# A change to a kernel

A Trainium2 kernel in raw Bass. Each change is traced through the code before it is run; then its result is given, and at the end why.

## The inputs

From the reference program:

~~~python
D_MODEL = 2048
BATCH = 1
SEQ = 256
DEPTH = 2
DEC_BATCH = 8
DEC_SEQ = 1
PAST_LEN = 2048
PAGE_SIZE = 128
N_EVEN = (DEPTH + 1) // 2
N_ODD = DEPTH // 2
EPS = 1e-6
NEG_INF = -1e30
A_HEADS = 16
A_KV_HEADS = 4
A_GROUP = A_HEADS // A_KV_HEADS
HEAD_DIM = 64
A_WIDTH = A_HEADS * HEAD_DIM
A_KV_WIDTH = A_KV_HEADS * HEAD_DIM
WINDOW = 128
SWA_BLOCK = 128
ROPE_THETA = 10000.0
CONV_DIM = D_MODEL // 2
CONV_W = 3
GLA_HEADS = 4
GLA_WIDTH = D_MODEL // 2
GLA_DV = GLA_WIDTH // GLA_HEADS
GLA_DK = GLA_DV // 2
GLA_K_WIDTH = GLA_HEADS * GLA_DK
GLA_RANK = 16
GLA_TAU = 16.0
GLA_CHUNK = 64
POOL_DIM = D_MODEL // 2
POOL_WINDOWS = (2, 4, 8, 16)
POOL_GROUPS = 4
POOL_GDIM = POOL_DIM // POOL_GROUPS
POOL_BUF = 15
D_FF = -(-8 * D_MODEL // (3 * 256)) * 256
EVEN_IN = A_WIDTH + 2 * A_KV_WIDTH + 3 * CONV_DIM
EVEN_OUT = A_WIDTH + CONV_DIM
ODD_IN = 2 * GLA_K_WIDTH + 2 * GLA_WIDTH + GLA_RANK + POOL_DIM
ODD_OUT = GLA_WIDTH + POOL_DIM
~~~

The reference program's inputs, by name, type and shape:

~~~text
x_prompt: float32 [1, 256, 2048]
x_sample: float32 [8, 1, 2048]
cache_swa_k: float32 [1, 8, 128, 4, 64]
cache_swa_v: float32 [1, 8, 128, 4, 64]
state_conv: float32 [1, 8, 2, 1024]
state_gla: float32 [1, 8, 4, 128, 256]
state_pool: float32 [1, 8, 15, 1024]
norm_mix: float32 [2, 2048]
norm_ffn: float32 [2, 2048]
w_in_even: float32 [1, 2048, 4608]
w_out_even: float32 [1, 2048, 2048]
q_norm: float32 [1, 64]
k_norm: float32 [1, 64]
attn_sinks: float32 [1, 16]
conv_w: float32 [1, 3, 1024]
w_in_odd: float32 [1, 2048, 4112]
w_out_odd: float32 [1, 2048, 2048]
w_alpha_up: float32 [1, 16, 512]
b_alpha: float32 [1, 512]
gla_out_norm: float32 [1, 256]
w_pool: float32 [1, 4, 256, 256]
pool_scale: float32 [1, 1024]
w_gate: float32 [2, 2048, 5632]
w_up: float32 [2, 2048, 5632]
w_down: float32 [2, 5632, 2048]
~~~

## The kernel

This version passes the check below. Parts that the changes do not touch are left out, as marked.

~~~python
from contextlib import ExitStack
import numpy as np
import concourse.bass as bass
from concourse import mybir
F32 = mybir.dt.float32
F32R = mybir.dt.float32r
BF16 = mybir.dt.bfloat16
I32 = mybir.dt.int32
ALU = mybir.AluOpType
ACT = mybir.ActivationFunctionType
AX = mybir.AxisListType.X
P = 128
D = 2048
TP, NB = 256, 8
T = TP + NB
KC = D // P
FF = 5632
FC = FF // P
HD, NH, NKV, GRP = 64, 16, 4, 4
PAST = 2048
EPS = 1e-6
GH, GDK, GDV = 4, 128, 256
CH = 64
NCH = TP // CH
# ... lines 25 to 28 left out
PAIR = 576
# ... lines 30 to 32 left out
ATT = 32
# ... lines 34 to 37 left out
DN_UNITS = FC // 2
# ... lines 39 to 49 left out
G_OUT_O = G_ODD + 9
G_FFN1 = G_OUT_O + 4
G_DN1 = G_FFN1 + 2 * GU_ITERS
V_MIX, V_FFN, V_CONV, V_PSC, V_BAL, V_GLA, V_Q, V_K = 0, 32, 64, 88, 96, 100, 102, 103
NVEC = 104
C_ID, C_BLK, C_ROT, C_TRI, C_CNT = 0, 128, 256, 384, 448
# ... lines 56 to 62 stand in the diff
OUT_O_ORDER = (4, 5, 6, 7, 0, 1, 2, 3)
ZR = 3072
ODD_COLS = (0, None, 512, 1024, 1536, 3088, 3600, 2048, 2560)
ODD_FIRST = (0, 8, 10, 18, 26, 34, 42, 50, 58)
def constants():
    c = np.zeros((P, C_ALL), np.float32)
    r = np.arange(P)
    c[:, C_ID:C_ID + P] = np.eye(P)
    c[:, C_BLK:C_BLK + P] = (r[:, None] // HD) == (r[None, :] // HD)
    half = HD // 2
    for m in range(P):
        if m % HD < half:
            c[m + half, C_ROT + m] = -1.0
        else:
            c[m - half, C_ROT + m] = 1.0
    inv = np.power(10000.0, -np.arange(half) / half).astype(np.float32)
    pos = np.concatenate([np.arange(TP), np.full(NB, PAST)]).astype(np.float32)
# ... lines 80 to 85 stand in the diff
    c[:, C_TRI:C_TRI + CH] = (r % CH)[:, None] <= np.arange(CH)[None, :]
    for k in (0, 32, 64):
        c[k:k + NB, C_ROW:C_ROW + NB] = np.eye(NB)
    for g, w in enumerate(WIN):
        c[:, C_CNT + 16 * g:C_CNT + 16 * g + 16] = np.float32(1.0) / np.minimum(w, np.arange(16) + 1).astype(np.float32)
    return c
def vectors(a):
    rows = [a[n].reshape(-1, P) for n in ("norm_mix", "norm_ffn", "conv_w", "pool_scale", "b_alpha", "gla_out_norm")]
    rows += [np.concatenate([a[n], a[n]], axis=1) for n in ("q_norm", "k_norm")]
    return np.ascontiguousarray(np.concatenate(rows, axis=0).T)
def decoder_step(nc, a, o):
# ... lines 97 to 100 left out
    with ctx:
        def sem(name):
            return ctx.enter_context(nc.semaphore(name))
        used = {}
        def put(name, shape, at, dt=F32):
            size = 1
            for s in shape[1:]:
                size *= s
            size *= 2 if dt == BF16 else 4
            used[name] = (at, at + size)
            return nc.alloc_sbuf_tensor_at(name, shape, dt, offset=at)
        def after(name):
            return (used[name][1] + 31) // 32 * 32
# ... lines 114 to 129 left out
        ones = put("ones", [P, P], after("seed"))
        cst = put("cst", [P, C_KEEP], after("ones"))
        vec = put("vec", [P, NVEC], after("cst"))
        eps = put("eps", [P, 1], after("vec"))
        small = put("small", [P, 64], after("eps"))
        small_a = put("small_a", [P, 1], after("small"))
        assert after("small_a") <= 229344, after("small_a")
        ident = cst[:, C_ID:C_ID + P]
        blk = cst[:, C_BLK:C_BLK + P]
        rot = cst[:, C_ROT:C_ROT + P]
        ya, yb = used["hh"][0], used["hl"][0]
        reg_a, end_a = ya + KC // 2 * PAIR * 4, used["hh"][1]
        reg_b, end_b = yb + KC // 2 * PAIR * 4, used["hl"][1]
        prob = put("prob", [P, 2, 4, 256], reg_b)
        vc = put("vc", [P, NB, 256], after("prob"))
        kcT = put("kcT", [P, 2 * NB, P], after("vc"))
        cst_e = put("cst_e", [P, C_ALL - C_KEEP], after("kcT"))
        qk = put("qk", [P, 10, T], reg_a)
        vF = put("vF", [P, 2, T], after("qk"))
        vT = put("vT", [P, 2, 256], after("vF"))
        pT = put("pT", [P, 2, 2, 512], after("vT"))
        conv_in = put("conv_in", [P, 4, 282], after("pT"))
        assert after("conv_in") <= end_a
# ... lines 153 to 167 stand in the diff
        oF_t = put("oF", [P, 4, PAIR], yb)
        oF = oF_t[:, :, 0:2 * T].rearrange("p a (b t) -> p a b t", b=2)
        qg = put("qg", [P, 4, T], reg_a)
        kg = put("kg", [P, 4, T], after("qg"))
        vf = put("vf", [P, 4, T], after("kg"))
        ext = put("ext", [P, 4, PB + TP], used["kg"][0])
        assert after("ext") <= after("vf")
# ... lines 175 to 179 left out
        qz = put("qz", [P, GH, NB * 2 * NB], after("zr"))
        pst = put("pst", [P, 8, P], after("qz"))
        assert after("pst") <= end_a, (after("pst"), end_a)
        dgo = put("dgo", [P, 2 * GH, P], after("ext"))
        assert after("dgo") <= after("vf")
        oT = [z.rearrange("p c t -> p (c t)")[:, 2 * GDV * (h % 2):2 * GDV * (h % 2 + 1)]
              for h, z in enumerate((ubuf[:, :, :], ubuf[:, :, :], sq4, sq4))]
        dS = put("dS", [CH + 2 * NB, GDV], reg_b)
        dgd = small[:, 16:32]
        osum, oroot, ovar = small[:, 32:41], small[:, 42:51], small[:, 52:61]
# ... lines 190 to 198 left out
        assert after("sqj") <= end_b, (after("sqj"), end_b)
        ps = ctx.enter_context(nc.psum_tensor("ps", [P, 8, 512], F32))
# ... lines 201 to 242 left out
        exp_done = sem("exp_done")
        pn_done = sem("pn_done")
        pt_done = sem("pt_done")
        pT_ok = sem("pT_ok")
        pv_done = sem("pv_done")
# ... lines 248 to 256 stand in the diff
        pTS_ps = sem("pTS_ps")
        pTS_ok = sem("pTS_ok")
        pvS = sem("pvS")
        prod_ok = sem("prod_ok")
        oS_ok = sem("oS_ok")
# ... lines 262 to 333 left out
        def split_hi(act, n, i=None, step=0, up=None):
# ... lines 335 to 345 left out
            for k, (dst, src) in enumerate(zip(pieces(whi, n, True), pieces(raw, n))):
                if n == 0 and k == 1:
                    act.wait_ge(raw_head, 16)
                ins = act.activation(dst, src, ACT.Copy)
            ins.then_inc(hi_done, 1)
        def split_lo(dve, n, i=None, step=0):
# ... lines 352 to 354 left out
            for dst, src, hi in zip(pieces(wlo, n, True), pieces(raw, n), pieces(whi, n, True)):
                ins = dve.tensor_tensor(dst, src, hi.bitcast(F32), ALU.subtract)
# ... lines 357 to 440 left out
        def _(pe):
            pe.wait_ge(ms_done, 2)
            for k in range(12):
                pe.matmul(ps[:, 7, 0:P], ones[:, :], ones[:, :], start=True, stop=True)
            def unit(n, yhi, ylo, k0, bank, first, last, i=None, step=0, taken=None, single=False):
# ... lines 446 to 448 left out
                def hi_part(t):
                    for m, r in enumerate((yhi, ylo)):
# ... lines 451 to 475 left out
            def norm_sum(m):
                pe.wait_ge(acc_sum, m + 1)
                if m == 0:
                    for k in range(2):
                        mm = pe.matmul(ps[:, k, T:T + T // 2], ones[:, :], acc4[:, 0, k * (T // 2):(k + 1) * (T // 2)], start=True, stop=True)
                else:
                    mm = pe.matmul(ps[:, 4, 0:T], ones[:, :], acc4[:, 0, :], start=True, stop=True)
                mm.then_inc(ss_done, 1)
            def qk_sum(q, n):
# ... lines 485 to 491 left out
                for t in range(n):
                    mm = pe.matmul(ps[:, qbank(q) + t, 0:T], blk, sq4[:, t, :], start=True, stop=True)
                mm.then_inc(qss, 1)
            def qk_rot(q, c0, n):
                pe.wait_ge(qnorm, q + 1)
                for t in range(n):
                    mm = pe.matmul(ps[:, qbank(q) + t, 0:T], rot, qk[:, c0 + t, :], start=True, stop=True)
                mm.then_inc(qrot, 1)
            def kv_T():
                pe.wait_ge(qk_ready, 3)
                pe.wait_ge(evac_g, G_EVEN + 3)
                for q in range(2):
                    for p in range(2):
                        mm = pe.transpose(ps[:, 4, (2 * q + p) * P:(2 * q + p + 1) * P], vF[:, p, q * P:(q + 1) * P], ident)
# ... lines 506 to 509 left out
            def scores(i):
# ... lines 511 to 514 left out
                for g in range(GRP):
                    for h in range(2):
                        rows = slice(HD * h, HD * (h + 1))
                        out = psf[:, (4 + 2 * h) * 512 + g * nk:(4 + 2 * h) * 512 + (g + 1) * nk]
                        mm = pe.matmul(out, qk[rows, 4 * p + g, q * P:(q + 1) * P], qk[rows, 8 + p, 0:nk], start=True, stop=True)
                mm.then_inc(sc_done, 1)
            def probs_T(i):
                q, p, nk = pair(i)
                pe.wait_ge(pn_done, 2 * i + 2)
                for h in range(2):
                    for kb in range(nk // P):
                        for g in range(GRP):
                            mm = pe.transpose(ps[:, 4 + 2 * h + kb, g * P:(g + 1) * P], prob[:, h, g, kb * P:(kb + 1) * P], ident)
                    mm.then_inc(pt_done, 1)
            def attend(i):
                q, p, nk = pair(i)
                pe.wait_ge(pT_ok, 2 * i + 2)
                for kb in range(nk // P):
                    for h in range(2):
                        kv = 2 * p + h
# ... lines 535 to 571 stand in the diff
                    pe.wait_ge(xl_done, j + 1)
                if g == 2 and j == 0:
                    pe.wait_ge(rot_read, 1)
                unit(U_EVEN + u, xh, xl, 2 * j, 4 if g == 1 else 0, j == 0, j == IN_UNITS - 1, single=True,
                     taken=(3 * g - 2, G_EVEN + g) if g > 2 and j == 0 else None)
                if u == 7:
                    norm_sum(0)
                for q, (c0, n) in enumerate(((0, 4), (4, 4), (8, 2))):
# ... lines 580 to 585 left out
                i, at = divmod(u - ATT, 8)
                if 0 <= i < 4 and at == 0:
                    scores(i)
                if 0 <= i < 4 and at == 5:
                    probs_T(i)
                if 0 <= i < 4 and at == 6:
# ... lines 592 to 603 stand in the diff
                        for j in range(IN_UNITS):
                            if j == 0:
                                pe.wait_ge(evac_g, at_turn(pe, i, 2, G - 1) if h == 0 else at_turn(pe, i, 2, G))
                            if h == 1 and j == 0 and not even:
                                pe.wait_ge(oc_ok, 2)
# ... lines 609 to 669 left out
            def k2_T():
                pe.wait_ge(k2_ok, 1)
                for h in range(GH):
                    cs = slice(h * P, (h + 1) * P)
                    for q in range(2):
                        pe.transpose(ps[:, 5 + q, cs], ubuf[:, h, q * P:(q + 1) * P], ident)
                    mm = pe.matmul(ps[0:NB, 7, cs], kg[:, h, TP:T], ident, start=True, stop=True)
                mm.then_inc(k2t_ps, 1)
            def v_T(half):
# ... lines 679 to 684 left out
                for t in range(4):
                    cs = slice(t * P, (t + 1) * P)
                    for q in range(2):
                        pe.transpose(ps[:, 5 + q, cs], vf[:, t, q * P:(q + 1) * P], ident)
                    mm = pe.matmul(ps[0:NB, 7, cs], vf[:, t, TP:T], ident, start=True, stop=True)
# ... lines 690 to 820 left out
        def _(act):
            steps = [0]
            def own(ins):
                steps[0] += 1
                ins.then_inc(ac, 1)
                act.wait_ge(ac, steps[0])
            act.dma_start(vec[:, :], a["vectors"]).then_inc(d_vec, 16)
            act.dma_start(raw[:, 0, 0:COLS], w_even[0:P, 0:COLS]).then_inc(raw_full[0], 16)
            def head_hi(p):
                act.wait_ge(d_x[p], 16)
                for c in (2 * p, 2 * p + 1):
                    ins = act.activation(xh[c], x[:, c, :], ACT.Copy, scale=vec[:, V_MIX + c:V_MIX + c + 1])
# ... lines 833 to 836 left out
            def norm_prep(m, g, taken, base):
                c0 = 4 * g
                act.wait_ge(evac_g, taken)
                for t in range(4):
                    ins = act.activation(xh[c0 + t], x[:, c0 + t, :], ACT.Copy, scale=vec[:, base + c0 + t:base + c0 + t + 1])
# ... lines 842 to 845 left out
            def inverse_root(r, v, sums, count):
                own(act.activation(r, sums, ACT.Ln, scale=1.0 / count, bias=eps[:, :]))
                act.activation(r, r, ACT.Exp, scale=-0.5)
                return act.activation(v, sums, ACT.Identity, scale=1.0 / count, bias=eps[:, :])
# ... lines 850 to 857 left out
            own(act.activation(small_a[:, :], eps[:, :], ACT.Ln))
# ... lines 859 to 865 left out
            def exps(i, h):
# ... lines 867 to 869 left out
                for g in range(GRP):
                    act.activation(prob[:, h, g, 0:nk], prob[:, h, g, 0:nk], ACT.Exp, scale=HD ** -0.5,
                                   bias=small[:, b + 4 + g:b + 5 + g], accum_out=small[:, b + 12 + g:b + 13 + g])
                act.activation(small[:, b + 16:b + 20], small[:, b + 8:b + 12], ACT.Exp).then_inc(exp_done, 1)
            def take_pT(i, h):
                nkb = pair(i)[2] // P
                act.wait_ge(pt_done, 2 * i + h + 1)
                if i:
                    act.wait_ge(pv_done, i)
                act.activation(pT[:, h, 0:nkb, :], ps[:, 4 + 2 * h:4 + 2 * h + nkb, :], ACT.Copy).then_inc(pT_ok, 1)
            def out_hi(i):
                q, p, nk = pair(i)
                act.wait_ge(pv_done, i + 1)
                act.activation(yh[:, 2 * p:2 * p + 2, :, q * P:(q + 1) * P],
                               ps[:, 4, :].rearrange("p (a b t) -> p a b t", a=2, b=2), ACT.Copy).then_inc(oh_done, 1)
            def conv_rows(h):
                act.wait_ge(conv_u, h + 1)
                act.dma_start(o_conv[:, 4 * h:4 * h + 4, :], conv_in[:, :, TP:282]).then_inc(d_ct, 16)
            for u in range(EVEN_GROUPS * IN_UNITS):
# ... lines 889 to 894 left out
                if u == 3:
                    act.dma_start(cst[:, :], a["consts"][:, 0:C_KEEP]).then_inc(d_cst, 16)
                    act.dma_start(cst_e[:, :], a["consts"][:, C_KEEP:C_ALL]).then_inc(d_cst, 16)
# ... lines 898 to 900 left out
                if u == 15:
                    act.dma_start(kcT[:, :, :], a["k_cache_T"]).then_inc(d_kc, 16)
                    act.dma_start(conv_st[:, :, :], a["conv_state_T"]).then_inc(d_even, 16)
                    act.dma_start(vc[:, :, :], a["cache_swa_v"][0].rearrange("b k h d -> k b (h d)")).then_inc(d_even, 16)
                if u == 8:
                    act.dma_start(sink_row[:, :], a["attn_sinks"].broadcast_to([P, NH])).then_inc(d_sink, 16)
# ... lines 907 to 913 stand in the diff
                if u == 20:
                    act.dma_start(o_vold, a["cache_swa_v"][0, :, 1:P]).then_inc(d_out, 16)
                for q, (c0, nq) in enumerate(((0, 4), (4, 4), (8, 2))):
                    if u == (9, 15, 23)[q]:
                        act.wait_ge(evac_g, G_EVEN + q + 1)
                        if q:
                            act.wait_ge(qnorm, q)
                        act.activation(sq4[:, 0:nq, :], qk[:, c0:c0 + nq, :], ACT.Square).then_inc(qsq, 1)
                    if u == (11, 17, 25)[q]:
                        act.wait_ge(qss, q + 1)
                        inverse_root(ubuf[:, 0:nq, :], sq4[:, 0:nq, :], ps[:, qbank(q):qbank(q) + nq, 0:T], HD).then_inc(qstd, 1)
                if u == 30:
                    act.wait_ge(kv_ps, 1)
                    act.activation(vT[:, :, :].rearrange("p q c -> p (q c)"), ps[:, 4, :], ACT.Copy).then_inc(kv_tok, 1)
                if u == 33:
                    act.wait_ge(qk_ready, 3)
                    act.wait_ge(evac_g, G_EVEN + 3)
                    act.dma_start(o_kv[:, 0, :, :], qk[:, 8:10, P:T]).then_inc(d_out, 16)
                    act.dma_start(o_kv[:, 1, :, :], vF[:, :, P:T]).then_inc(d_out, 16)
                for h in range(2):
                    if u == (52, 71)[h]:
                        act.wait_ge(conv_y, h + 1)
                        act.activation(yh[:, 4 + 2 * h:6 + 2 * h, :, :], by_two(gbuf[:, :, :]), ACT.Copy).then_inc(conv_h, 1)
                i, at = divmod(u - ATT, 8)
                if 0 <= i < 4 and at in (1, 2):
                    exps(i, at - 1)
                if 0 <= i < 4 and at == 5:
                    take_pT(i, 0)
                    take_pT(i, 1)
                if 0 <= i < 4 and at == 6:
# ... lines 944 to 960 stand in the diff
                if u == 70:
                    conv_rows(1)
            def out_proj(U, G, m, base, split_rows):
                for q in range(4):
                    for j in range(IN_UNITS):
# ... lines 966 to 968 left out
            def ffn(layer, U, G, m):
                def gate_up(i, peeled):
# ... lines 971 to 979 left out
                    act.activation(dst, by_two(ubuf[:, :, :]), ACT.Copy).then_inc(hh_done, 1)
# ... lines 981 to 990 left out
                for k in range(4 * DN_UNITS):
                    split_hi(act, U2 + k + AHEAD)
                    q, at = divmod(k, DN_UNITS)
                    if q and at == 2:
# ... lines 995 to 1015 left out
            def key_rows(b):
# ... lines 1017 to 1020 left out
                act.activation(kdiag[:, b % 2, :], k3[:, :].bitcast(F32), ACT.Copy, scale=cst[0:K3, C_ROW + b:C_ROW + b + 1]
                               ).then_inc(kdg, 1)
            def pool_rows(half):
                hs = slice(4 * half, 4 * half + 4)
                act.wait_ge(evac_g, G_ODD + 6 + half)
                act.dma_start(o_pp[:, hs, :], ext[:, :, TP:TP + PB]).then_inc(d_pt[0], 16)
                act.dma_start(o_ps[:, hs, :], pst[:, hs, :]).then_inc(d_pt[1], 16)
            for s in range(U_OUT_O - U_ODD):
# ... lines 1029 to 1031 left out
                if s == 11:
                    act.wait_ge(zb_ok, 1)
                    own(act.activation(sq4[:, :, :], acc4[:, :, :], ACT.Abs))
                if s == 12:
                    own(act.activation(sq4[:, :, :], sq4[:, :, :], ACT.Exp, scale=-1.0))
                    act.activation(sq4[:, :, :], sq4[:, :, :], ACT.Ln, bias=ones[:, 0:1]).then_inc(ln_ok, 1)
                if s == 15:
                    act.wait_ge(b_ok, 1)
                    act.activation(acc4[:, :, :], gbuf[:, :, :], ACT.Exp, scale=1.0 / 16)
                    act.activation(sq4[:, :, :], gbuf[:, :, :], ACT.Exp, scale=-1.0 / 16).then_inc(eb_ok, 1)
                if s == 18:
                    act.wait_ge(df_ok, 1)
                    act.activation(ubuf[:, :, 0:TP], ubuf[:, :, 0:TP], ACT.Exp, scale=1.0 / 16).then_inc(edf_ok, 1)
                if s == 21:
                    act.wait_ge(k2t_ps, 1)
                    act.activation(k2t[:, :, :], ps[:, 5:7, :], ACT.Copy)
                    act.wait_ge(pad3_ok, 1)
                    for k in (0, 32):
                        ins = act.activation(k3[k:k + NB, :], ps[0:NB, 7, :], ACT.Copy)
                    ins.then_inc(k2t_ok, 1)
                for half in range(2):
                    if s == 27 + 8 * half:
                        act.wait_ge(vt_ps, half + 1)
                        cs = slice(half * COLS, (half + 1) * COLS)
# ... lines 1056 to 1087 left out
                for half in range(2):
                    if s == 42 + 8 * half:
                        pool_rows(half)
                    if 44 + 8 * half <= s < 48 + 8 * half:
                        c = 4 * half + s - 44 - 8 * half
                        act.wait_ge(pm_ps, c + 1)
                        act.activation(hh_c[8 + c], ps[:, 4, 0:T], ACT.Copy,
                                       scale=vec[:, V_PSC + c:V_PSC + c + 1]).then_inc(pmh, 1)
                if s == 56:
                    act.wait_ge(so_ps, 16)
                    for k in range(2):
                        rows = slice(CH * k, CH * k + 2 * NB)
# ... lines 1100 to 1105 left out
                for half in range(2):
                    if s == (62, 65)[half]:
                        act.wait_ge(oc_ok, half + 1)
                        act.activation(yh[:, 2 * half:2 * half + 2, :, :], oF[:, 2 * half:2 * half + 2, :, :], ACT.Copy).then_inc(och, 1)
# ... lines 1110 to 1132 left out
        def _(dve):
            steps = [0]
            def own(ins):
                steps[0] += 1
                ins.then_inc(dv, 1)
                dve.wait_ge(dv, steps[0])
            def head_lo(p):
                dve.wait_ge(xh_done, p + 1)
                for c in (2 * p, 2 * p + 1):
                    ins = dve.scalar_tensor_tensor(xl[c], x[:, c, :], vec[:, V_MIX + c:V_MIX + c + 1], xh[c].bitcast(F32),
                                                   ALU.mult, ALU.subtract)
                ins.then_inc(xl_done, 1)
            def norm_rest(r, c0, base):
                dve.wait_ge(xh_done, r + 5)
                for c in range(c0, c0 + 4):
                    ins = dve.scalar_tensor_tensor(xl[c], x[:, c, :], vec[:, base + c:base + c + 1], xh[c].bitcast(F32),
                                                   ALU.mult, ALU.subtract)
                ins.then_inc(xl_done, 1)
            def sum_squares(m):
                dve.wait_ge(acc_done, 3 * m + 3)
                own(dve.tensor_tensor(acc4[:, 0:2, :], acc4[:, 0:2, :], acc4[:, 2:4, :], ALU.add))
                dve.tensor_tensor(acc4[:, 0, :], acc4[:, 0, :], acc4[:, 1, :], ALU.add).then_inc(acc_sum, 1)
            def add_head():
                dve.wait_ge(sq_done, 4)
                dve.tensor_tensor(gbuf[:, :, :], gbuf[:, :, :], ubuf[:, :, :], ALU.add).then_inc(acc_done, 1)
                dve.wait_ge(acc_done, 2)
                dve.tensor_tensor(acc4, acc4, gbuf[:, :, :], ALU.add).then_inc(acc_done, 1)
                sum_squares(0)
            def add_squares(m, g):
# ... lines 1162 to 1164 left out
                dve.tensor_tensor(acc4, acc4, sq4, ALU.add).then_inc(acc_done, 1)
                if g == 3:
                    sum_squares(m)
            def refine(r, v, scratch, out):
                own(dve.tensor_tensor(scratch, r, r, ALU.mult))
                own(dve.scalar_tensor_tensor(scratch, scratch, -0.5, v, ALU.mult, ALU.mult))
                return dve.scalar_tensor_tensor(out, scratch, 1.5, r, ALU.add, ALU.mult)
# ... lines 1172 to 1175 left out
            def take(G, dst, scale, tiles=4, done=None, bank=0):
                for t in range(tiles):
# ... lines 1178 to 1181 left out
                    ins = dve.tensor_tensor(dst(t), ps[:, bank + t, 0:T], scale, ALU.mult)
# ... lines 1183 to 1192 left out
            def row_max(i, h):
# ... lines 1194 to 1196 left out
                mask = cst_e[:, C_MASK - C_KEEP + 2 * P - nk:C_MASK - C_KEEP + 2 * P].unsqueeze(1).broadcast_to([P, GRP, nk])
                dve.wait_ge(sc_done, i + 1)
                if i:
                    dve.wait_ge(pt_done, 2 * i - 1 + h)
                own(dve.tensor_tensor(prob[:, h, :, 0:nk],
                                      psf[:, (4 + 2 * h) * 512:(4 + 2 * h) * 512 + 4 * nk].rearrange("p (g k) -> p g k", g=4),
                                      mask, ALU.add))
                own(dve.reduce_max(small[:, b:b + 4], prob[:, h, :, 0:nk], AX))
                own(dve.scalar_tensor_tensor(small[:, b + 4:b + 8], small[:, b:b + 4], -HD ** -0.5,
                                             nsink_row[:, 4 * kv:4 * kv + 4], ALU.mult, ALU.min))
                dve.tensor_tensor(small[:, b + 8:b + 12], small[:, b + 4:b + 8], sink_row[:, 4 * kv:4 * kv + 4],
                                  ALU.add).then_inc(negm_done, 1)
            def normalise(i, h):
# ... lines 1210 to 1212 left out
                own(dve.tensor_tensor(small[:, b + 12:b + 16], small[:, b + 12:b + 16], small[:, b + 16:b + 20], ALU.add))
                own(dve.reciprocal(small[:, b + 20:b + 24], small[:, b + 12:b + 16]))
                dve.tensor_tensor(prob[:, h, :, 0:nk], prob[:, h, :, 0:nk],
                                  small[:, b + 20:b + 24].unsqueeze(2).broadcast_to([P, GRP, nk]), ALU.mult).then_inc(pn_done, 1)
            def out_lo(i):
                q, p, nk = pair(i)
                dve.wait_ge(oh_done, i + 1)
                at = (slice(0, P), slice(2 * p, 2 * p + 2), slice(0, 2), slice(q * P, (q + 1) * P))
                dve.tensor_tensor(yl[at], ps[:, 4, :].rearrange("p (a b t) -> p a b t", a=2, b=2), yh[at].bitcast(F32),
                                  ALU.subtract).then_inc(o_done, 1)
            def conv(h, j):
                for t in range(4):
                    w = vec[:, V_CONV + 8 * j + 4 * h + t:V_CONV + 8 * j + 4 * h + t + 1]
                    for dst, src in ((gbuf[:, t, 0:TP], conv_in[:, t, j:j + TP]),
                                     (gbuf[:, t, TP:T], conv_in[:, t, 258 + NB * j:266 + NB * j])):
                        if j == 0:
                            ins = dve.tensor_scalar(dst, src, w, None, ALU.mult)
                        else:
                            ins = dve.scalar_tensor_tensor(dst, src, w, dst, ALU.mult, ALU.add)
                own(ins)
# ... lines 1233 to 1235 left out
            for u in range(EVEN_GROUPS * IN_UNITS):
# ... lines 1237 to 1248 left out
                if u == 8:
                    norm_factor(0)
                    take(G_EVEN, lambda t: qk[:, t, :], rstd[:, :], done=U_EVEN + IN_UNITS)
                if u == 16:
                    dve.wait_ge(d_sink, 16 * 5)
                    dve.wait_ge(d_vec, 16)
# ... lines 1255 to 1263 stand in the diff
                             bank=4 if g == 1 else 0)
                    elif g:
                        h, part = divmod(g - 3, 3)
                        if part == 0:
                            if h:
                                dve.wait_ge(conv_l, 1)
                            take(G_EVEN + g, lambda t: gbuf[:, t, :], rstd[:, :], done=done)
                        elif part == 1:
# ... lines 1272 to 1276 left out
                            dve.tensor_tensor(conv_in[:, :, 2:258], ubuf[:, :, 0:TP], gbuf[:, :, 0:TP], ALU.mult)
                            dve.tensor_tensor(conv_in[:, :, 274:282], ubuf[:, :, TP:T], gbuf[:, :, TP:T], ALU.mult)
# ... lines 1279 to 1291 left out
                for q, (c0, n) in enumerate(((0, 4), (4, 4), (8, 2))):
                    cs = slice(c0, c0 + n)
                    gain = vec[:, V_Q:V_Q + 1] if q < 2 else vec[:, V_K:V_K + 1]
                    if u == (11, 18, 26)[q]:
                        dve.wait_ge(qstd, q + 1)
                        own(refine(ubuf[:, 0:n, :], sq4[:, 0:n, :], gbuf[:, 0:n, :], ubuf[:, 0:n, :]))
                        dve.scalar_tensor_tensor(qk[:, cs, :], qk[:, cs, :], gain, ubuf[:, 0:n, :], ALU.mult, ALU.mult).then_inc(qnorm, 1)
                    if u == (14, 21, 29)[q]:
                        cos = cst_e[:, C_COS - C_KEEP:C_COS - C_KEEP + T].unsqueeze(1).broadcast_to([P, n, T])
                        sin = cst_e[:, C_SIN - C_KEEP:C_SIN - C_KEEP + T].unsqueeze(1).broadcast_to([P, n, T])
                        dve.wait_ge(qrot, q + 1)
                        dve.tensor_tensor(gbuf[:, 0:n, :], ps[:, qbank(q):qbank(q) + n, 0:T], sin, ALU.mult).then_inc(rot_read, 1)
                        own(dve.tensor_tensor(qk[:, cs, :], qk[:, cs, :], cos, ALU.mult))
                        dve.tensor_tensor(qk[:, cs, :], qk[:, cs, :], gbuf[:, 0:n, :], ALU.add).then_inc(qk_ready, 1)
                        dve.wait_ge(qk_ready, q + 1)
                i, at = divmod(u - ATT, 8)
                if 0 <= i < 4 and at in (0, 1):
                    row_max(i, at)
                if 0 <= i < 4 and at in (2, 3):
                    normalise(i, at - 2)
# ... lines 1312 to 1355 stand in the diff
                if u == 69:
                    dve.wait_ge(oh_done, 5)
                    dve.wait_ge(oS_ok, 1)
                    dve.tensor_tensor(yl[:, 0:4, :, TP:T], prod[:, :].rearrange("p (a c b) -> p a c b", a=4, c=2),
                                      yh[:, 0:4, :, TP:T].bitcast(F32), ALU.subtract).then_inc(o_done, 1)
            def residual(done, q):
                h = q % 2
                dve.wait_ge(units_done, done)
                dve.tensor_tensor(x[:, 4 * q:4 * q + 4, :], ps[:, 4 * h:4 * h + 4, 0:T], x[:, 4 * q:4 * q + 4, :],
                                  ALU.add).then_inc(evac_g, 1)
# ... lines 1366 to 1375 left out
            def ffn(layer, U, G, m):
                scale = rstd[:, :].unsqueeze(1).broadcast_to([P, 4, T])
                it = 11 * layer
                def gate_up(i, peeled):
                    for k in range(2 * IN_UNITS):
# ... lines 1381 to 1385 left out
                        if k == IN_UNITS - 1:
                            dve.wait_ge(units_done, at_turn(dve, i, 2 * IN_UNITS, U + IN_UNITS))
                            dve.tensor_tensor(gbuf[:, :, :], ps[:, 0:4, 0:T], scale, ALU.mult).then_inc(evac_g, 1)
                    dve.wait_ge(units_done, at_turn(dve, i, 2 * IN_UNITS, U + 2 * IN_UNITS))
                    dve.tensor_tensor(ubuf[:, :, :], ps[:, 4:8, 0:T], scale, ALU.mult).then_inc(evac_g, 1)
# ... lines 1391 to 1395 left out
                    at = slice(0, 2) if i is None else bass.ds(dve.snap(i * 2), 2)
                    dve.wait_ge(hh_done, at_turn(dve, i, 1, it + 1))
                    dve.tensor_tensor(hl[:, at, :, :], by_two(ubuf[:, :, :]), hh[:, at, :, :].bitcast(F32), ALU.subtract).then_inc(hid_done, 1)
# ... lines 1399 to 1405 left out
                for q in range(4):
# ... lines 1407 to 1412 left out
                    if q < 3:
                        dve.wait_ge(units_done, U2 + DN_UNITS * (q + 1))
                        dve.tensor_tensor(stage[:, :, :], ps[:, 4 * h:4 * h + 4, 0:T], x[:, 4 * q:4 * q + 4, :],
                                          ALU.add).then_inc(evac_g, 1)
                        continue
                    for t in range(4):
# ... lines 1419 to 1422 left out
                        dve.tensor_tensor(stage[:, t, :], ps[:, 4 + t, 0:T], x[:, 12 + t, :], ALU.add).then_inc(evac_y, 1)
# ... lines 1424 to 1426 left out
            group_end = {s0 + (IN_UNITS if c is not None else 2) - 1: q for q, (c, s0) in enumerate(zip(ODD_COLS, ODD_FIRST))}
            def gla_states(h):
# ... lines 1429 to 1432 left out
                own(dve.tensor_copy(st[:, h % 2, 0, :], ps[:, 5, 0:GDV]))
                for n in range(1, NCH):
                    ins = dve.scalar_tensor_tensor(st[:, h % 2, n, :], st[:, h % 2, n - 1, :],
                                                   acc4[:, h, CH * n + CH - 1:CH * n + CH],
                                                   ps[:, 5 + n % 2, (n // 2) * GDV:(n // 2 + 1) * GDV], ALU.mult, ALU.add)
                    if n < NCH - 1:
                        own(ins)
                ins.then_inc(st_ok, 1)
            def dec_state(q):
# ... lines 1442 to 1444 left out
                for k in range(2):
                    h = 2 * hp + k
                    ins = dve.scalar_tensor_tensor(sgl[:, q % 4, k, :], sgl[:, q % 4, k, :], acc4[:, h, TP + b:TP + b + 1],
                                                   ps[:, 5 + q % 2, k * GDV:(k + 1) * GDV], ALU.mult, ALU.add)
# ... lines 1449 to 1466 left out
            for s in range(U_OUT_O - U_ODD):
# ... lines 1468 to 1516 left out
                if s == 13:
                    dve.wait_ge(ln_ok, 1)
                    dve.wait_ge(zb_ok, 1)
                    own(dve.scalar_tensor_tensor(acc4[:, :, :], acc4[:, :, :], 0.0, sq4[:, :, :], ALU.min, ALU.subtract))
                if s == 14:
                    dve.wait_ge(d0_ok, 3)
                    flat = [z[:, :, :].rearrange("p h t -> p (h t)") for z in (gbuf, d0, acc4)]
                    dve.tensor_tensor_scan(flat[0], flat[1], flat[2], 0.0, ALU.mult, ALU.add).then_inc(b_ok, 1)
                if s == 17:
                    scale = GDK ** -0.5
# ... lines 1527 to 1529 left out
                    for hp in range(2):
                        ins = dve.tensor_scalar(qz[:, 2 * hp:2 * hp + 2, NB * hp:NB * hp + 120:2 * NB + 1], qg[:, 2 * hp:2 * hp + 2, TP:T],
                                                scale, None, ALU.mult)
                    own(ins)
                    dve.scalar_tensor_tensor(qg[:, :, :], qg[:, :, :], scale, acc4[:, :, :], ALU.mult, ALU.mult)
                    dve.tensor_tensor(sq4[:, :, :], kg[:, :, :], sq4[:, :, :], ALU.mult).then_inc(kd_ok, 1)
                if s == 18:
                    bb = gbuf[:, :, 0:TP].rearrange("p h (n t) -> p h n t", n=NCH)
                    dve.tensor_tensor(ubuf[:, :, 0:TP].rearrange("p h (n t) -> p h n t", n=NCH),
                                      bb[:, :, :, CH - 1:CH].broadcast_to([P, GH, NCH, CH]), bb, ALU.subtract).then_inc(df_ok, 1)
                if s == 19:
                    dve.wait_ge(edf_ok, 1)
                    dve.tensor_tensor(ubuf[:, :, 0:TP], kg[:, :, 0:TP], ubuf[:, :, 0:TP], ALU.mult).then_inc(k2_ok, 1)
                if s == 20:
                    dve.wait_ge(att_ps, 1)
                    dve.wait_ge(k2_ok, 1)
                    mask = cst[:, C_TRI:C_TRI + CH].bitcast(I32).unsqueeze(1).broadcast_to([P, 8, CH])
                    dve.copy_predicated(attS[:, :, :], mask, ps[:, 4, :].rearrange("p (q c) -> p q c", q=8)).then_inc(att_ok, 1)
                if s == 21:
                    dve.wait_ge(k2t_ok, 1)
                    dve.tensor_tensor(k3[64:K3, :], ps[0:NB, 7, :], k3[0:NB, :].bitcast(F32), ALU.subtract).then_inc(lo3_ok, 1)
                if s in (27, 35):
                    half = (s - 27) // 8
                    cs = slice(half * COLS, (half + 1) * COLS)
                    dve.wait_ge(vt_ok, half + 1)
                    dve.tensor_tensor(v3[32:32 + NB, cs], ps[0:NB, 7, :], v3[0:NB, cs].bitcast(F32), ALU.subtract).then_inc(lo3_ok, 1)
# ... lines 1556 to 1563 left out
                if s == 57:
                    dve.wait_ge(ostd, 1)
                    own(refine(oroot, ovar, osum, oroot))
                    for c in range(2 * GH):
                        dve.tensor_scalar(dgo[:, c, :], ident, oroot[:, c:c + 1], None, ALU.mult)
                    for r in (0, CH):
                        rows = slice(r, r + 2 * NB)
                        ins = dve.tensor_scalar(dgd[rows, :], ident[rows, rows], oroot[rows, 8:9], None, ALU.mult)
# ... lines 1572 to 1574 left out
                for half in range(2):
# ... lines 1576 to 1584 left out
                    hs = slice(2 * half, 2 * half + 2)
                    if s == (61, 65)[half]:
                        dve.wait_ge(sg_silu, half + 1)
                        dve.wait_ge(oss, half + 1)
                        for t in range(4):
                            ins = dve.scalar_tensor_tensor(oF[:, 2 * half + t // 2, t % 2, :], ps[:, 4 + t, 0:T],
# ... lines 1591 to 1599 left out
        def _(pool):
            steps = [0]
            def own(ins):
                steps[0] += 1
                ins.then_inc(pl, 1)
                pool.wait_ge(pl, steps[0])
            pool.memset(eps[:, :], EPS).then_inc(ms_done, 1)
# ... lines 1607 to 1612 stand in the diff
            pool.wait_ge(ms_done, 2)
            pool.memset(d0[:, :, 0:TP:CH], 0.0).then_inc(d0_ok, 2)
            pool.memset(d0[:, :, TP:T], 0.0).then_inc(d0_ok, 1)
            def window_sums(g):
                w, cp = WIN[g], 2 * (g % 2)
                pool.wait_ge(evac_g, G_ODD + 6 + g // 2)
# ... lines 1619 to 1622 left out
                src = ext[:, cp:cp + 2, 0:PB + TP]
                k, n, lvl = 1, PB + TP, 0
                while k < w:
                    n -= k
                    dst = tree[:, lvl, :, 0:n]
                    ins = pool.tensor_tensor(dst, src[:, :, 0:n], src[:, :, k:k + n], ALU.add)
                    k *= 2
                    if k < w:
                        own(ins)
# ... lines 1632 to 1641 left out
_OUTS = [(P, KC, T), (P, 2, 2, T - P), (NB, P - 1, NKV, HD), (NB, P - 1, NKV, HD), (P, 8, 26), (1, 1, GH, GDK, GDV),
         (1, NB, GH, GDK, GDV), (P, 8, PB), (P, 8, P)]
def chunked(rows):
    n = rows.shape[-1] // P
    return np.ascontiguousarray(np.moveaxis(rows.reshape(rows.shape[:-1] + (n, P)), (-1, -2), (0, 1)))
def unchunked(t):
    return np.ascontiguousarray(np.moveaxis(t, (0, 1), (-1, -2)).reshape(t.shape[2:] + (t.shape[0] * t.shape[1],)))
def kernel(**inputs):
# ... lines 1650 to 1656 left out
    arrays["k_cache_T"] = np.ascontiguousarray(given["cache_swa_k"][0].reshape(NB, P, 2, P).transpose(3, 0, 2, 1).reshape(P, 2 * NB, P))
# ... lines 1658 to 1661 left out
    o = [nc.dram_tensor(f"out_{i}", s, F32, kind="ExternalOutput").ap() for i, s in enumerate(_OUTS)]
# ... lines 1663 to 1666 left out
    kv = [unchunked(kv[:, i]).reshape(T - P, NKV, HD) for i in range(2)]
# ... lines 1668 to 1670 left out
    pst = unchunked(pst.reshape(P, 8, NB, 16))
    return (y[None, :TP], y[TP:, None], prompt[0], prompt[1], conv[None, None, :2], gp, unchunked(pp)[None, None],
            sample[0], sample[1], conv[None, 10:].reshape(1, 2, NB, 1024).transpose(0, 2, 1, 3), gs, pst[None, :, 1:])
~~~

## The check

Each version is built for the chip and then run in the instruction-level simulator with its race detector on. The run must end, and the outputs must be finite and agree with the reference within bounds. A version can fail by a data race, a semaphore race, a deadlock, NaN or inf, wrong values, a read of memory that it has not written, or a refusal by the build. The simulator fills memory that was never written with NaN and refuses most reads of bytes that still belong to an earlier tile.

## Change 1, to the kernel above

~~~diff
--- before.py
+++ after.py
@@ -56,7 +56,8 @@
 C_ROW = C_CNT + 4 * 16
 C_KEEP = C_ROW + NB
 C_COS, C_SIN, C_MASK = C_KEEP, C_KEEP + T, C_KEEP + 2 * T
-C_ALL = C_MASK + 2 * P
+C_HALF = C_MASK + 2 * P
+C_ALL = C_HALF + P
 K3 = 72
 OUT_E_ORDER = (4, 5, 6, 0, 1, 2, 3, 7)
 ATTN_UNITS = (3, 4, 5, 6)
@@ -80,6 +81,7 @@
     ang = (pos[None, :] * inv[r % half][:, None]).astype(np.float32)
     c[:, C_COS:C_COS + T] = np.cos(ang)
     c[:, C_SIN:C_SIN + T] = np.sin(ang)
+    c[:, C_HALF:C_HALF + P] = (r[:, None] // 32 % 2) == (r[None, :] // HD)
     k = np.arange(P)
     c[:, C_MASK:C_MASK + P] = np.where(k[None, :] >= r[:, None], 0.0, -1e30)
     c[:, C_MASK + P:C_MASK + 2 * P] = np.where(k[None, :] <= r[:, None], 0.0, -1e30)
@@ -153,15 +155,20 @@
         conv_st = put("conv_st", [P, 8, 16], after("cst_e"))
         sT = put("sT", [P, P], after("conv_st"))
         pS = put("pS", [P, 132], after("sT"))
-        pTS = put("pTS", [P, 192], after("pS"))
+        pTS = put("pTS", [P, HD], after("pS"))
         prod = put("prod", [P, 64], after("pTS"))
         dg = put("dg", [P, 64], after("prod"))
         sink_row = put("sink_row", [P, 16], after("dg"))
         sink_col = put("sink_col", [P, 1], after("sink_row"))
         nsink_row = put("nsink_row", [P, 16], after("sink_col"))
         nsink_col = put("nsink_col", [P, 1], after("nsink_row"))
-        qd = put("qd", [P, 2, NB, 2, 4], after("nsink_col"))
-        assert after("qd") <= end_b, (after("qd"), end_b)
+        assert after("nsink_col") <= end_b, (after("nsink_col"), end_b)
+        qd = put("qd", [P, 2, NB * (HD + 1)], used["prob"][0])
+        prod2 = put("prod2", [P, 2, HD], after("qd"))
+        assert after("prod2") <= after("prob")
+        pd = put("pd", [P, 2, NB * (HD + 1)], used["pT"][0])
+        assert after("pd") <= after("pT")
+        by_half = cst_e[:, C_HALF - C_KEEP:C_HALF - C_KEEP + P]
         yh, yl = hh, hl
         hh_c, hl_c = ([z[:, c // 2, c % 2, :] for c in range(FC)] for z in (hh, hl))
         vtok = put("vtok", [P, 2, 1024], ya)
@@ -248,9 +255,12 @@
         oh_done = sem("oh_done")
         o_done = sem("o_done")
         qd_ok = sem("qd_ok")
+        qd_zero = sem("qd_zero")
+        pd_zero = sem("pd_zero")
+        pd_ok = sem("pd_ok")
+        oR_ok = sem("oR_ok")
+        oR_T = sem("oR_T")
         sS_done = sem("sS_done")
-        sT_ok = sem("sT_ok")
-        sR_done = sem("sR_done")
         nS_done = sem("nS_done")
         eS_done = sem("eS_done")
         pS_ok = sem("pS_ok")
@@ -535,37 +545,33 @@
                         mm = pe.matmul(ps[HD * h:HD * (h + 1), 4, :], vT[:, kb, kv * HD:(kv + 1) * HD], pT[:, h, kb, :],
                                        start=kb == 0, stop=kb == nk // P - 1)
                 mm.then_inc(pv_done, 1)
-            def by_bc(flat):
-                return flat.rearrange("p (r c b) -> p r c b", r=2, c=8)
             def dec_scores():
                 pe.wait_ge(o_done, 4)
                 pe.wait_ge(d_kc, 16)
                 pe.wait_ge(qd_ok, 1)
+                pe.wait_ge(prod_ok, 1)
+                for b in range(NB):
+                    for p in range(2):
+                        pe.matmul(ps[HD * p:HD * (p + 1), 4, 0:P], qd[:, p, b * HD:(b + 1) * HD], kcT[:, 2 * b + p, :],
+                                  start=b == 0, stop=b == NB - 1)
                 for p in range(2):
-                    for b in range(NB):
-                        mm = pe.matmul(by_bc(ps[:, 4, 0:P])[:, :, 4 * p:4 * p + 4, b], kcT[:, 2 * b + p, :], qd[:, p, b, :, :],
-                                       start=True, stop=True)
+                    mm = pe.matmul(ps[HD * p:HD * (p + 1), 4, P:P + 1], prod2[:, p, :], ones[:, 0:1], start=True, stop=True)
                 mm.then_inc(sS_done, 1)
-            def dec_rows():
-                pe.wait_ge(sT_ok, 1)
-                pe.wait_ge(prod_ok, 1)
-                pe.transpose(ps[:, 5, 0:P], sT[:, :], ident)
-                for r in (0, HD):
-                    mm = pe.matmul(ps[r:r + HD, 5, P:P + 1], prod[r:r + HD, :], ones[r:r + HD, 0:1], start=True, stop=True)
-                mm.then_inc(sR_done, 1)
             def dec_probs_T():
                 pe.wait_ge(pS_ok, 1)
                 pe.transpose(ps[:, 6, 0:P], pS[:, 0:P], ident)
-                pe.matmul(ps[:, 6, P:P + HD], blk, dg[:, :], start=True, stop=True).then_inc(pTS_ps, 1)
+                pe.matmul(ps[:, 5, P:P + HD], by_half, dg[:, :], start=True, stop=True).then_inc(pTS_ps, 1)
             def dec_attend():
-                pe.wait_ge(pTS_ok, 1)
+                pe.wait_ge(pd_ok, 1)
                 pe.wait_ge(d_even, 16 * 2)
-                for p in range(2):
-                    for b in range(NB):
-                        c = (p * NB + b) * 8
-                        mm = pe.matmul(ps[:, 7, c:c + 8].rearrange("p (r c) -> p r c", r=2), vc[:, b, p * P:(p + 1) * P],
-                                       by_bc(pTS[:, 0:P])[:, :, 4 * p:4 * p + 4, b], start=True, stop=True)
+                for b in range(NB):
+                    for p in range(2):
+                        mm = pe.matmul(ps[HD * p:HD * (p + 1), 7, 0:P], pd[:, p, b * HD:(b + 1) * HD], vc[:, b, p * P:(p + 1) * P],
+                                       start=b == 0, stop=b == NB - 1)
                 mm.then_inc(pvS, 1)
+            def dec_out_T():
+                pe.wait_ge(oR_ok, 1)
+                pe.transpose(ps[:, 5, 0:P], sT[:, :], ident).then_inc(oR_T, 1)
             for u in range(EVEN_GROUPS * IN_UNITS):
                 g, j = divmod(u, IN_UNITS)
                 if g == 0:
@@ -592,12 +598,12 @@
                     attend(i)
                 if u == 64:
                     dec_scores()
-                if u == 65:
-                    dec_rows()
+                if u == 66:
+                    dec_probs_T()
                 if u == 67:
-                    dec_probs_T()
+                    dec_attend()
                 if u == 68:
-                    dec_attend()
+                    dec_out_T()
             def out_proj(U, G, order, tiles, even):
                 with pe.Fori(0, 2, 1) as i:
                     for h in range(2):
@@ -907,7 +913,7 @@
                 if u in (10, 11, 12, 13):
                     r, p = divmod(u - 10, 2)
                     src = a["attn_sinks"][0, 8 * p + 4 * r:8 * p + 4 * r + 4].unsqueeze(1).unsqueeze(2)
-                    at = HD * r + 32 * p
+                    at = HD * p + 32 * r
                     act.dma_start(sink_col[at:at + 32, :], src.broadcast_to([4, NB, 1])).then_inc(d_sink, 16)
                 if u == 18:
                     act.dma_start(o_kold, a["cache_swa_k"][0, :, 1:P]).then_inc(d_out, 16)
@@ -944,17 +950,17 @@
                     out_hi(i)
                 if u == 41:
                     conv_rows(0)
-                if u == 64:
-                    act.wait_ge(sS_done, 1)
-                    act.activation(sT[:, :], ps[:, 4, 0:P], ACT.Copy).then_inc(sT_ok, 1)
                 if u == 65:
                     act.wait_ge(nS_done, 1)
-                    act.activation(pS[:, 0:P + 1], ps[:, 5, 0:P + 1], ACT.Exp, scale=HD ** -0.5,
+                    act.activation(pS[:, 0:P + 1], ps[:, 4, 0:P + 1], ACT.Exp, scale=HD ** -0.5,
                                    bias=small[:, 49:50], accum_out=small[:, 51:52])
                     act.activation(small[:, 52:53], small[:, 50:51], ACT.Exp).then_inc(eS_done, 1)
+                if u == 66:
+                    act.wait_ge(pTS_ps, 1)
+                    act.activation(pTS[:, :], ps[:, 5, P:P + HD], ACT.Copy).then_inc(pTS_ok, 1)
                 if u == 67:
-                    act.wait_ge(pTS_ps, 1)
-                    act.activation(pTS[:, :], ps[:, 6, 0:192], ACT.Copy).then_inc(pTS_ok, 1)
+                    act.wait_ge(pvS, 1)
+                    act.activation(sT[:, :], ps[:, 7, 0:P], ACT.Copy).then_inc(oR_ok, 1)
                 if u == 69:
                     act.wait_ge(oS_ok, 1)
                     act.activation(yh[:, 0:4, :, TP:T], prod[:, :].rearrange("p (a c b) -> p a c b", a=4, c=2), ACT.Copy).then_inc(oh_done, 1)
@@ -1255,9 +1261,9 @@
                     dve.wait_ge(d_cst, 32)
                     dve.tensor_scalar(nsink_row[:, :], sink_row[:, :], -1.0, None, ALU.mult)
                     dve.tensor_scalar(nsink_col[:, :], sink_col[:, :], -1.0, None, ALU.mult)
-                    dve.tensor_tensor(dg[:, :], ident[:, 0:HD], ident[:, HD:P], ALU.add)
+                    halves = ident.rearrange("p (a r k) -> p a r k", a=2, r=2)
+                    dve.tensor_tensor(dg[:, :].rearrange("p (a k) -> p a k", a=2), halves[:, :, 0, :], halves[:, :, 1, :], ALU.add)
                     own(dve.memset(conv_in[:, :, 0:2], 0.0))
-                    own(dve.memset(qd[:, :, :, :, :], 0.0))
                 if j == IN_UNITS - 1:
                     if 0 < g < 3:
                         take(G_EVEN + g, lambda t: qk[:, 4 * g + t, :] if 4 * g + t < 10 else vF[:, t - 2, :], rstd[:, :], done=done,
@@ -1312,44 +1318,53 @@
                 if 0 <= i < 4 and at == 6:
                     out_lo(i)
                 if u == 62:
+                    dve.wait_ge(qd_zero, 1)
+                    to = qd[:, :, :].rearrange("p a (b k) -> p a b k", b=NB)
                     for r in range(2):
                         rows = slice(HD * r, HD * (r + 1))
-                        ins = dve.tensor_copy(qd[rows, :, :, r, :],
+                        ins = dve.tensor_copy(to[rows, :, :, 32 * r:32 * (r + 1):NB],
                                               qk[rows, 0:8, TP:T].rearrange("p (q c) b -> p q b c", q=2))
                     ins.then_inc(qd_ok, 1)
                 if u == 63:
-                    for p in range(2):
-                        k = qk[:, 8 + p, TP:T].unsqueeze(1).broadcast_to([P, 4, NB])
-                        ins = dve.tensor_tensor(prod[:, 32 * p:32 * p + 32].rearrange("p (c b) -> p c b", c=4),
-                                                qk[:, 4 * p:4 * p + 4, TP:T], k, ALU.mult)
+                    for r in range(2):
+                        rows = slice(HD * r, HD * (r + 1))
+                        for p in range(2):
+                            k = qk[rows, 8 + p, TP:T].unsqueeze(1).broadcast_to([HD, 4, NB])
+                            ins = dve.tensor_tensor(prod2[rows, p, 32 * r:32 * (r + 1)].rearrange("p (c b) -> p c b", c=4),
+                                                    qk[rows, 4 * p:4 * p + 4, TP:T], k, ALU.mult)
                     ins.then_inc(prod_ok, 1)
-                if u == 65:
-                    dve.wait_ge(sR_done, 1)
-                    own(dve.reduce_max(small[:, 48:49], ps[:, 5, 0:P + 1], AX))
+                if u == 64:
+                    dve.wait_ge(sS_done, 1)
+                    own(dve.reduce_max(small[:, 48:49], ps[:, 4, 0:P + 1], AX))
                     own(dve.scalar_tensor_tensor(small[:, 49:50], small[:, 48:49], -HD ** -0.5, nsink_col[:, :], ALU.mult, ALU.min))
                     dve.tensor_tensor(small[:, 50:51], small[:, 49:50], sink_col[:, :], ALU.add).then_inc(nS_done, 1)
-                if u == 66:
+                if u == 65:
                     dve.wait_ge(eS_done, 1)
                     own(dve.tensor_tensor(small[:, 51:52], small[:, 51:52], small[:, 52:53], ALU.add))
                     own(dve.reciprocal(small[:, 53:54], small[:, 51:52]))
                     own(dve.tensor_scalar(pS[:, 0:P + 1], pS[:, 0:P + 1], small[:, 53:54], None, ALU.mult))
                     dve.tensor_scalar(dg[:, :], dg[:, :], pS[:, P:P + 1], None, ALU.mult).then_inc(pS_ok, 1)
-                for h, steps_at in enumerate(((44, 45, 50), (64, 65, 66))):
+                for h, steps_at in enumerate(((44, 45, 50), (67, 69, 70))):
                     if u in steps_at:
                         conv(h, steps_at.index(u))
                 if u == 51:
                     conv_times(0)
+                if u == 66:
+                    dve.wait_ge(pTS_ps, 1)
+                    dve.wait_ge(pd_zero, 1)
+                    dve.tensor_copy(pd[:, :, :].rearrange("p a (b k) -> p a b k", b=NB)[:, :, :, 0:HD:NB],
+                                    ps[:, 6, 0:P].rearrange("p (a k b) -> p a b k", a=2, k=NB)).then_inc(pd_ok, 1)
                 if u == 68:
-                    dve.wait_ge(pvS, 1)
+                    dve.wait_ge(oR_T, 1)
                     dve.wait_ge(pTS_ok, 1)
                     for p in range(2):
                         v = vF[:, p, TP:T].unsqueeze(1).broadcast_to([P, 4, NB])
                         ins = dve.tensor_tensor(prod[:, 32 * p:32 * p + 32].rearrange("p (c b) -> p c b", c=4),
-                                                pTS[:, P + 32 * p:P + 32 * p + 32].rearrange("p (c b) -> p c b", c=4), v, ALU.mult)
+                                                pTS[:, 32 * p:32 * p + 32].rearrange("p (c b) -> p c b", c=4), v, ALU.mult)
                     own(ins)
                     for r in range(2):
                         rows = slice(HD * r, HD * (r + 1))
-                        mine = ps[rows, 7, 0:P].rearrange("p (q b r c) -> p q r c b", q=2, b=NB, r=2)[:, :, r, :, :]
+                        mine = ps[rows, 5, 0:P].rearrange("p (q r c b) -> p q r c b", q=2, r=2, c=4)[:, :, r, :, :]
                         sums = prod[rows, :].rearrange("p (q c b) -> p q c b", q=2, c=4)
                         ins = dve.tensor_tensor(sums, mine, sums, ALU.add)
                     ins.then_inc(oS_ok, 1)
@@ -1607,6 +1622,11 @@
             pool.memset(ones[:, :], 1.0).then_inc(ms_done, 1)
             pool.wait_ge(ms_done, 2)
             pool.memset(small[:, :], 0.0).then_inc(small_ok, 1)
+            pool.wait_ge(pt_done, 8)
+            pool.memset(qd[:, :, :], 0.0)
+            pool.memset(prod2[:, :, :], 0.0).then_inc(qd_zero, 1)
+            pool.wait_ge(pv_done, 4)
+            pool.memset(pd[:, :, :], 0.0).then_inc(pd_zero, 1)
             pool.wait_ge(evac_g, G_ODD)
             pool.wait_ge(units_done, U_ODD)
             own(pool.memset(d0[:, :, :], 1.0))
~~~

### Trace

1. Hunks in order.
- Constants: adds C_HALF. C_ALL grows by 128 columns, and so does `cst_e`.
- Layout: `pTS` shrinks to 64 columns. `qd` moves onto `prob`, with `prod2` after it. `pd` goes onto `pT`.
- Semaphores: adds qd_zero, pd_zero, pd_ok, oR_ok and oR_T. Removes sT_ok and sR_done.
- PE: scores go to bank 4 as 64-row halves, transposed probabilities to bank 6, self weights to bank 5, values to bank 7, and the output transpose to bank 5. Calls sit at u = 64, 66, 67, 68.
- ACT: `sink_col` order, exps at 65, `pTS` copy at 66, `sT` copy at 67.
- DVE: new `dg`, `qd`, `prod2` and `pd` writes; conv(1) at 67, 69, 70.
- Pool: memsets of `qd`, `prod2` and `pd`.

2. Space. C_KEEP = 520, C_MASK = 1048, C_HALF = 1304, C_ALL = 1432. `cst_e` goes from 3136 to 3648 bytes (+512), `pTS` from 768 to 256 (-512), and `qd` (512) leaves the tail. The tail is therefore 512 bytes shorter than before. `qd` is 2*520*4 = 4160 and `prod2` 512, together 4672 of the 8192 bytes of `prob`. `pd` is 4160 of the 8192 bytes of `pT`. All the asserts hold.

3. Do the zero fills collide with attention? `pool.wait_ge(pt_done, 8)`: each of four pairs increments twice, so 8 means every transpose that reads `prob` is complete. Exps and normalisation lie behind those through pn_done. `pool.wait_ge(pv_done, 4)` covers the last read of `pT`, whose ACT writes PE had awaited through pT_ok. The increment of qd_zero sits on the `prod2` memset only. The Trainium skill gives strict FIFO per Q7 core, so completion on all cores implies that each had finished the `qd` share first. DVE waits qd_zero at u=62 and pd_zero at u=66. No gap here.

4. Diagonal layout of `qd`. The write goes to 65b + 32r + 8c in partitions 64r to 64r+63, and the read takes `b * HD:(b + 1) * HD`. Relative to 64b the column is b + 32r + 8c: b=0, r=0, c=0 gives 0; b=3, r=1, c=2 gives 51; b=7, r=1, c=3 gives 63. Each stays inside its own block, so score row 64p + 32r + 8c + b receives its query against `kcT[:, 2 * b + p, :]` and zeros from other batches. The accumulation is right.

5. Accumulation flags. In bank 4, p=0 writes quadrants 0-1 and p=1 writes 2-3, so each start at b=0 clears only its own quadrants. The skill's PSUM page makes groups in different quadrants independent. The later self-score start into column 128 clears bits, not data, after both groups have ended. Bank 7 has the same shape. Bits are in order.

6. Self path. `prod2` column 32r+8c+b in partitions of r sums over 64 features to row 64p+32r+8c+b. The sinks go to 64p+32r with heads 8p+4r onward, which agrees. `dg` has a one in column 32p+8c+b for that row. `by_half[k, m]` selects r(k) = m//64, so the product puts the self probability on the 64 partitions of the right half. PE's read of `cst_e` follows pS_ok, behind DVE's `d_cst, 32` wait at u=16. This path is correct.

7. Bank sharing. PE writes bank 4 after o_done 4. DVE reduces it, then nS_done lets ACT read it, so the two readers do not overlap. At u=66 DVE reads bank 6 and ACT bank 5, both after pTS_ps, which is attached to the second of PE's in-order instructions. PE rewrites bank 5 at u=68 after oR_ok, which ACT posts on an instruction later than its bank 5 read in a strict FIFO. DVE then waits oR_T and pTS_ok. Bank 7 was last read by take_pT, and pT_ok 8 was awaited by attend. No collision is found.

8. Cycle check. DVE 63 gives prod_ok; PE 64 gives sS_done; DVE 64 gives nS_done; ACT 65 gives eS_done; DVE 65 gives pS_ok; PE 66 gives pTS_ps; DVE 66 gives pd_ok; PE 67 gives pvS; ACT 67 gives oR_ok; PE 68 gives oR_T; DVE 68 gives oS_ok. No arrow goes back in u. The removed sT_ok and sR_done waits leave no user in the printed lines. The weight-split lookahead is left out, but the printed chain has no cycle.

9. conv(1) at 67, 69, 70 uses `gbuf` and `conv_in` after the group 7 take at u=63 and before the group 8 take at u=71. No printed line touches `gbuf` between. `prod` is now written first at u=68, then awaited with own before the add.

10. Does `pd` hold the probabilities that the value matmul needs? The transpose of `pS` leaves column 64a + 8k + b in bank 6, where k = 4r + c. The value matmul reads `pd[:, p, b * HD:(b + 1) * HD]` against `vc[:, b, ...]`, so block b must hold P(k, b) at relative column 8k+b, address 65b + 8k. The destination view is `p a (b k) -> p a b k` sliced `0:HD:NB`, shape [128, 2, 8, 8] with axes (a, b, k). The source view is `"p (a k b) -> p a k b"`, shape [128, 2, 8, 8] with axes (a, k, b). Shapes agree, so nothing is refused, yet index (i, j) copies source column 8i + j to address 65i + 8j.
- i=0, j=0: column 0 to address 0, right.
- i=0, j=1: address 8 wants k=1, b=0, column 8; it gets column 1, which is k=0, b=1.
- i=3, j=5: address 235 wants column 43; it gets column 29, k=3, b=5.
- i=7, j=7: right.
Only i = j is right; 56 of 64 pairs per half are swapped between head and batch.

11. Could a later permutation undo it? Block i multiplies the values of batch i, so row 8j+i becomes probabilities of (head i, batch j) times values of batch i. That mixes batches inside the sum, and no reordering recovers it. The final view `(q r c b) -> p q r c b` expects plain 8k+b order, and the self term from step 6 uses that order too. The result is finite but wrong.

12. Weighing. The orderings in steps 3, 7 and 8 close, and so do space and flags. What remains is certain on every schedule: the axis order of the `pd` copy corrupts decode attention and, through the residual, the sample rows. The forecast is finite outputs that disagree with the reference.

Verdict before the run: it gives wrong values (chance of passing: 3 in 100).

### Result

The version passed the check. It also gave the right result on a Trainium2 chip.

## Why change 1 passed

A near version failed with a data race:

~~~text
PsumBankConflict: PSUM bank conflict (core 0): DVE READ(ps) and the earlier Activation READ(ps) both use PSUM bank 6, partitions 0-31, and nothing orders them: the earlier instruction is Activation instruction #196 and engine DVE is only synchronized with Activation instructions through #195.
Prior Instruction I-13687 : ACT Activation wait:S[pTS_ps]>=1 out=[dt.float32@pTS_80_set:[[64, 128], [1, 64]]] in=[dt.float32@ps_set+3200:[[4096, 128], [1, 64]], 0, 1, 0] func=ActivationFunctionType.Copy  update:S[pTS_ok]++1
[cut]
~~~

From that version to this one:

~~~diff
--- before.py
+++ after.py
@@ -561,5 +561,5 @@
                 pe.wait_ge(pS_ok, 1)
                 pe.transpose(ps[:, 6, 0:P], pS[:, 0:P], ident)
-                pe.matmul(ps[:, 6, P:P + HD], by_half, dg[:, :], start=True, stop=True).then_inc(pTS_ps, 1)
+                pe.matmul(ps[:, 5, P:P + HD], by_half, dg[:, :], start=True, stop=True).then_inc(pTS_ps, 1)
             def dec_attend():
                 pe.wait_ge(pd_ok, 1)
@@ -958,5 +958,5 @@
                 if u == 66:
                     act.wait_ge(pTS_ps, 1)
-                    act.activation(pTS[:, :], ps[:, 6, P:P + HD], ACT.Copy).then_inc(pTS_ok, 1)
+                    act.activation(pTS[:, :], ps[:, 5, P:P + HD], ACT.Copy).then_inc(pTS_ok, 1)
                 if u == 67:
                     act.wait_ge(pvS, 1)
~~~

The tightest place is u=66. One semaphore, `pTS_ps`, releases two readers: DVE copies `ps[:, 6, 0:P]` into `pd`, and ACT copies the self weights into `pTS`. Neither waits for the other. The lines that keep this right are `pe.matmul(ps[:, 5, P:P + HD], by_half, dg[:, :], ...)` and ACT's matching read of `ps[:, 5, P:P + HD]`. They put the readers in banks 5 and 6.

The near version differs only in those two lines and used bank 6 for both. Its message names DVE READ and Activation READ on bank 6, with DVE synchronized through #195 while the read is #196. The printed input `ps_set+3200` is 6*512 + 128, the old self-weight columns. The PSUM skill page states the rule too: two engines on one bank and quadrant collide, read against read included, even on disjoint columns.

The values also hold. The source view is `"p (a k b) -> p a b k"`, so column 8k+b lands at 65b+8k. The slice starting at 64b therefore sees it at 8k+b, the row order that the scores used. Bank 5 is reused at u=68 only after `pe.wait_ge(oR_ok, 1)`. ACT posts `oR_ok` on an instruction after its bank 5 read, and the skill page gives ACT's queue as strict FIFO.

The trace in hindsight. Step 10 went wrong. It quoted the source view as `"p (a k b) -> p a k b"`, but the printed line reads `ps[:, 6, 0:P].rearrange("p (a k b) -> p a b k", a=2, k=NB)`. The transposition was taken as absent without comparing the quotation with the code. Both sides of the copy have axes (a, b, k).

Recounted, b=0, k=1 takes column 8 to address 8, and b=3, k=5 takes column 43 to 65*3 + 40 = 235. The trace itself listed 43 as the column wanted there. No pair is swapped, so "56 of 64" is false.

Step 11's mixing of batches and step 12's certain fault rest on that misquotation and fall with it. Since both axes have size 8, matching shapes could not decide the question; only the letters after the arrow could. Step 7 did separate the u=66 readers correctly, by bank 5 and bank 6. The sums in step 2 and the order in step 8 recount correctly.

To carry over. When a copy permutes two axes of equal size, re-read the rearrange string character by character and carry one off-diagonal element through it. Where one semaphore releases ACT and DVE readers of PSUM, check that they use different banks or quadrants, because disjoint columns do not separate them.
